# A change to a kernel

A Trainium2 kernel in raw Bass. Each change is traced through the code before it is run; then its result is given, and at the end why.

## The inputs

From the reference program:

~~~python
D_MODEL = 1024
BATCH = 1
SEQ = 256
DEPTH = 4
CHUNK = 64
N_MIXERS = 3
A_HEADS = 16
A_HEAD_DIM = D_MODEL // A_HEADS
A_LEFT_CHUNKS = 8
A_BAND = (A_LEFT_CHUNKS + 1) * CHUNK
A_REL_CLIP = 128
B_HEADS = 4
B_KEY_DIM = D_MODEL // 2
B_VAL_DIM = D_MODEL
B_HK = B_KEY_DIM // B_HEADS
B_HV = B_VAL_DIM // B_HEADS
B_GATE_RANK = 16
B_GATE_TAU = 16.0
C_HEADS = 8
C_HEAD_DIM = D_MODEL // (2 * C_HEADS)
C_Q_BLOCK = 128
T5_BUCKETS = 32
T5_MAX_DIST = 128
FFN_HIDDEN = ((8 * D_MODEL + 3 * 256 - 1) // (3 * 256)) * 256
DN_ALPHA = (2.0 * DEPTH) ** 0.25
DN_BETA = (8.0 * DEPTH) ** -0.25
N_A = (DEPTH + 2) // 3
N_B = (DEPTH + 1) // 3
N_C = DEPTH // 3
LN_EPS = 1e-5
RMS_EPS = 1e-6
DEPTH_2 = 1
N_MEM = 256
A_HEADS_2 = 8
A_HEAD_DIM_2 = 64
A_WIDTH = A_HEADS_2 * A_HEAD_DIM_2
IDX_HEADS = 8
IDX_DIM = 64
TOPK_MAX = 256
Q_BLOCK = 128
CONV_WIDTH = 512
CONV_K = 3
X_HEADS = 4
X_HEAD_DIM = D_MODEL // X_HEADS
D_FF = 2816
ROPE_THETA = 10000.0
EPS = 1e-6
_drawn_inputs = setup_inputs
def setup_inputs(seed=0):
    out = dict(first_inputs(seed))
    for name, value in second_inputs(seed + 1).items():
        if name != "x":
            out[name + "_2"] = value
    return out
def setup_inputs(seed=0):
    import zlib
    import numpy as np
    out = dict(_drawn_inputs(seed))
    spreads = {}
    factors = {'a_rel_bias': 4.552,
     'b_b_g': 3.72,
     'b_g_norm': 6.476,
     'c_lam_q2': 3.849,
     'c_lam_k2': 2.903,
     'c_g_norm': 7.308,
     'ffn2_pre_g_2': 2.928,
     'ffn2_post_g_2': 4.27}
    for name, (base, spread) in spreads.items():
        noise = np.random.default_rng([zlib.crc32(name.encode()), seed]).standard_normal(out[name].shape)
        drawn = base * np.exp(spread * noise) if base else spread * noise
        out[name] = __import__('jax').numpy.asarray(drawn.astype(out[name].dtype))
    for name, factor in factors.items():
        out[name] = (out[name] * factor).astype(out[name].dtype)
    return out
~~~

## The kernel

This version passes the check below. Parts that the changes do not touch are left out, as marked.

~~~python
import math
from contextlib import ExitStack
import numpy as np
import concourse.bass as bass
from concourse import mybir
F32 = mybir.dt.float32
F32R = mybir.dt.float32r
ALU = mybir.AluOpType
ACT = mybir.ActivationFunctionType
AX = mybir.AxisListType
P = 128
D = 1024
S = 256
NB = S // P
KD = D // P
CH = 64
# ... lines 17 to 21 left out
MASKED = -1e30
TAKEN = -3e38
TOPK = 64
A_CLIP = 128
A_TAB = 2 * A_CLIP + 1
A_H = 16
C_H = 8
T5_N = 32
REL = 2 * S
UNIT = 2048
RAW_SLOTS = 3
SPLIT_SLOTS = 4
class Engine:
    def __init__(self, sem, name):
        self.sem, self.name, self.count, self.seen, self.program = sem, name, 0, {}, []
    def wait(self, after):
        for sem, value in after:
            key = sem.name
            if self.seen.get(key, 0) < value:
                self.seen[key] = value
                self.program.append((None, sem, value))
    def do(self, make, after=()):
        self.wait(after)
        self.count += 1
        self.program.append((make, self.sem, 1))
        return (self.sem, self.count)
    def quiet(self, make, after=()):
        self.wait(after)
        self.program.append((make, None, 0))
    def dma(self, sem, value, out, in_, after=()):
        self.wait(after)
        self.program.append((lambda e: e.dma_start(out, in_), sem, 16))
        return (sem, value)
    def emit(self, e):
        for make, sem, n in self.program:
            if make is None:
                e.wait_ge(sem, n)
            elif sem is None:
                make(e)
            else:
                make(e).then_inc(sem, n)
def build_program(nc, ins, out, stop=None):
    with ExitStack() as ctx:
        def semaphore(name):
            return ctx.enter_context(nc.semaphore(name))
        def sbuf(name, shape, dt=F32, scope=None):
# ... lines 68 to 72 left out
        sp = Engine(semaphore("sp_unused"), "sp")
# ... lines 74 to 78 left out
        xT = [sbuf("xT_hi", [P, KD, S], F32R), sbuf("xT_lo", [P, KD, S], F32R)]
# ... lines 80 to 84 left out
        bank = [ctx.enter_context(nc.psum_tensor(f"bank{i}", [P, 1024], F32)) for i in range(4)]
        def half(i):
            return bank[i // 2][:, 512 * (i % 2):512 * (i % 2) + 512]
        bank_free = [[] for _ in range(8)]
        one_shot = [0]
        def load(engine, name, out_ap, in_ap, after=()):
            one_shot[0] += 1
            return engine.dma(semaphore(f"dma_{name}"), 16, out_ap, in_ap, after)
# ... lines 93 to 101 left out
        st = Stream()
        def issue_load():
# ... lines 104 to 106 left out
            sp.dma(raw_sem[n % RAW_SLOTS], 16 * (n // RAW_SLOTS + 1), dst, src,
                   st.split_done.get(n - RAW_SLOTS, ()))
            st.loaded += 1
        def issue_split():
# ... lines 111 to 117 left out
            lo = dve.do(lambda e: e.tensor_tensor(l, r, h.bitcast(F32), ALU.subtract), [arrived, hi, *free])
# ... lines 119 to 122 left out
        def pump(limit=SPLIT_SLOTS):
            while limit and st.split < len(units) and st.split < st.used + SPLIT_SLOTS:
                issue_split()
                limit -= 1
        def take(tiles, cols):
            n = st.used
            assert units[n][1:] == (tiles, cols), (n, units[n], tiles, cols)
            while st.split <= n:
                issue_split()
            parts = [x[n % SPLIT_SLOTS][:, 0:tiles * cols].rearrange("p (t c) -> p t c", c=cols) for x in (w_hi, w_lo)]
            st.used += 1
            return n, parts, st.split_done[n]
        PASSES = ((0, 0), (0, 1), (1, 0))
        def halves_F(aT, k0, tiles, cols, psum, ready, evacuate, pumps=2):
            held = []
            def step(m):
                if m == 0:
                    held.extend(take(tiles, cols))
                n, w, split = held
                after = [*split, *ready()]
                for t in range(tiles):
                    for i, (wi, ai) in enumerate(PASSES):
                        o, lhsT, rhs = psum[:, m, :], w[wi][:, t, m * P:(m + 1) * P], aT[ai][:, k0 + t, :]
                        start, stop = t == 0 and i == 0, t == tiles - 1 and i == 2
                        make = (lambda e, o=o, lhsT=lhsT, rhs=rhs, start=start, stop=stop:
                                e.matmul(o, lhsT, rhs, start=start, stop=stop))
                        if stop and m == cols // P - 1:
                            token = pe.do(make, after)
                        else:
                            pe.quiet(make, after)
                if m == cols // P - 1:
                    st.freed[n] = token
                    evacuate(token)
                    pump(pumps)
            return [lambda m=m: step(m) for m in range(cols // P)]
        def products_F(aT, k0, tiles, count, ready, evacuate, first_bank=0):
            steps = []
            for c in range(count):
                r = (first_bank + c) % 4
                ps = half(r).rearrange("p (m n) -> p m n", n=S)
                def done(token, c=c, r=r, ps=ps):
                    bank_free[r] = evacuate(c, ps, token)
                steps += halves_F(aT, k0, tiles, 256, ps, lambda r=r: [*ready, *bank_free[r]], done)
            return steps
        def rows_T(b, aT, unit, k0, tiles, cols, psum, first, last, after, halves=None):
            n, w, split = unit
            for c in (range((cols + 511) // 512) if halves is None else halves):
                width = min(512, cols - 512 * c)
                for t in range(tiles):
                    for i, (ai, wi) in enumerate(PASSES):
                        o = psum[c][:, 0:width]
                        lhsT = aT[ai][:, k0 + t, b * P:(b + 1) * P]
                        rhs = w[wi][:, t, 512 * c:512 * c + width]
                        start, stop = first and t == 0 and i == 0, last and t == tiles - 1 and i == 2
                        make = (lambda e, o=o, lhsT=lhsT, rhs=rhs, start=start, stop=stop:
                                e.matmul(o, lhsT, rhs, start=start, stop=stop))
                        if t == tiles - 1 and i == 2:
                            token = pe.do(make, [*split, *after])
                        else:
                            pe.quiet(make, [*split, *after])
            return token
        def opening_T(aT, steps, psums, ready, banks_ready, second):
            held = []
            done = []
            for s, step in enumerate(steps):
                held.append(take(*step[1:]))
                token = rows_T(0, aT, held[s], *step, psums[0], s == 0, s == len(steps) - 1, [*ready, *banks_ready(0)])
                if s == len(steps) - 2:
                    ready_1 = second()
            done.append(token)
            for s, step in enumerate(steps):
                token = rows_T(1, aT, held[s], *step, psums[1], s == 0, s == len(steps) - 1, [*ready_1, *banks_ready(1)])
                st.freed[held[s][0]] = token
# ... lines 196 to 232 stand in the diff
            t = dve.do(lambda e: e.tensor_scalar(col, col, factor * k, eps * k, ALU.mult, ALU.add), [token])
            return pool.do(lambda e: e.tensor_tensor(col, col, minus_half[:, 0:w], ALU.pow), [t, half_ready])
        def sum_of_squares(col, src, scratch, after):
            return act.do(lambda e: e.activation(scratch, src, ACT.Square, accum_out=col), after)
        def split_activation(hi, lo, src, after, free):
            a = act.do(lambda e: e.activation(hi, src, ACT.Copy), [*after, *free])
            b = dve.do(lambda e: e.tensor_tensor(lo, src, hi.bitcast(F32), ALU.subtract), [*after, a, *free])
            return [a, b]
        def to_feature_major(src, block, dst, ready, free, tiles=KD, t0=0, gain=None, banks=(4, 5), defer=None):
            if defer is not None:
                return lambda: to_feature_major(src, block, dst, ready, free, tiles, t0, gain, banks)
            tokens = []
            for q in range(0, tiles, 4):
                k = min(4, tiles - q)
                bk = banks[(q // 4) % len(banks)]
# ... lines 248 to 277 left out
        def units_cols_F(w, c0, n, rows=D):
            for c in range(n):
                unit_F(w, 0, rows, c0 + c * 256, 256)
        def units_rows_T(w, rows, c0=0, cols=D):
# ... lines 282 to 294 left out
        def plan():
# ... lines 296 to 324 left out
            units_rows_T(ins["xattn_w_o_2"][0], D)
            units_ffn(ins["ffn2_w1_2"][0], 0, ins["ffn2_w3_2"][0], 0, ins["ffn2_w2_2"][0])
        plan()
        for _ in range(RAW_SLOTS):
            issue_load()
        gain_free = [[], []]
# ... lines 331 to 340 stand in the diff
            pre_gain[name] = (t[:, :], [token])
        ext_dram = {"a0": nc.dram_tensor("ext_a0", [A_H, REL], F32, kind="Internal").ap(),
                    "a1": nc.dram_tensor("ext_a1", [A_H, REL], F32, kind="Internal").ap(),
                    "c": nc.dram_tensor("ext_c", [C_H, REL], F32, kind="Internal").ap()}
        ext_ready = {}
        def bias_rows():
            flat = work[:, :, :].rearrange("p b d -> p (b d)")
            sel_a = flat[:, 0:3 * REL].rearrange("p (t n) -> p t n", n=REL)
            sel_c = gain_g[0:T5_N, REL:2 * REL]
            ext = {"a0": flat[0:A_H, 3 * REL:4 * REL], "a1": gain_g[0:A_H, 0:REL], "c": gain_b[0:C_H, 0:REL]}
# ... lines 351 to 364 stand in the diff
                    if key == "c":
                        t = pe.do(lambda e, ps=ps: e.matmul(ps[0:C_H, :], tab_c, sel_c, start=True, stop=True), [*ready[key], *bank_free[4 + j]])
                    else:
                        for k, rows in enumerate((P, P, 1)):
                            t = pe.do(lambda e, ps=ps, j=j, k=k, rows=rows: e.matmul(
                                ps[0:A_H, :], tab_a[j][0:rows, k, :], sel_a[0:rows, k, :], start=k == 0, stop=k == 2),
                                [*ready[key], *bank_free[4 + j]])
# ... lines 372 to 378 stand in the diff
            tokens = []
            for b in range(NB):
                nk = P * (b + 1)
# ... lines 382 to 392 stand in the diff
        work_free = [[], []]
        stats_free = [[], []]
        resid_read = [[], []]
        xT_free = [[], []]
        xT_ready = [[], []]
        acc_T = [[half(2 * b + c) for c in range(2)] for b in range(NB)]
        def acc_ready(b):
            return [*bank_free[2 * b], *bank_free[2 * b + 1]]
        def steps_T(rows, cols=D, k0=0):
            tiles = UNIT // cols
# ... lines 403 to 408 stand in the diff
            def hand_on(self, b):
                if self.to_xT:
                    src, token = self.next_input[b]
                    xT_ready[b] = to_feature_major(src, b, xT, token, xT_free[b], gain=self.gain)
                    (resid_read if self.gain is None else work_free)[b] = list(xT_ready[b])
        class LayerNorm(Norm):
            gain = None
# ... lines 416 to 454 left out
        class PostNorm(Norm):
            def __init__(self, name, factor, then):
                self.g = load_gain(0, name, ins[name][0])
                self.factor, self.sq, self.next_input = factor, [[], []], [None, None]
                self.to_xT = then is not None
                self.gain = pre_gain[then] if then else None
            def gather(self, b, c, done):
                sl = slice(512 * c, 512 * c + 512)
                self.sq[b].append(sum_of_squares(stats[:, b, c:c + 1], half(self.banks + 2 * b + c), work[:, b, sl], [done, *work_free[b], *stats_free[b]]))
            def finish(self, b):
                row, wk, s = resid[:, b, :], work[:, b, :], stats[:, b, :]
                t = dve.do(lambda e: e.tensor_tensor(s[:, 2:3], s[:, 0:1], s[:, 1:2], ALU.add), self.sq[b])
                r = rsqrt_of(s[:, 2:3], t, RMS_EPS, 1.0 / D, scale=self.factor)
                parts, fin = [], []
                for c in range(2):
                    sl = slice(512 * c, 512 * c + 512)
                    t = dve.do(lambda e, sl=sl, c=c: e.scalar_tensor_tensor(wk[:, sl], half(self.banks + 2 * b + c), s[:, 2:3], gain_g[:, sl],
                                                                           op0=ALU.mult, op1=ALU.mult), [r, self.g, *self.sq[b]])
                    bank_free[self.banks + 2 * b + c] = [t]
                    parts.append(t)
                    fin.append(dve.do(lambda e, sl=sl: e.tensor_tensor(row[:, sl], row[:, sl], wk[:, sl], ALU.add),
                                      [t, *resid_token[b], *resid_read[b]]))
                stats_free[b] = gain_free[0] = parts
                work_free[b] = resid_token[b] = fin
                if self.to_xT:
                    self.next_input[b] = (wk, pre_norm(resid, b, fin))
# ... lines 481 to 560 left out
        def transpose_p(soft, r, slots, nkb, src, ready, banks, backwards=False):
# ... lines 562 to 582 left out
        def interleaved(jobs, score, transpose, values, fill):
            score(0)
            fill(-1, 1)
            for n in range(jobs):
                transpose(n)
                if n + 1 < jobs:
                    score(n + 1)
                fill(n, 0)
                values(n)
                fill(n, 1)
        def groups_qkv(name, arena_free, before, scope, after_v):
# ... lines 594 to 610 left out
            def evac(c, ps, token):
                g, dst = c // 2, (qT, kT)[c % 2][:, (c // 2) % 2, :, :]
                free = [token, *arena_free, *(qk_free[g - 2] if g >= 2 else [])]
                if c % 2 == 0:
                    u = [act.do(lambda e, d=d, b=b: e.activation(d, ps[:, :, b * P:(b + 1) * P], ACT.Copy), free)
                         for b, d in enumerate(queries_backwards(dst))]
                else:
                    u = [act.do(lambda e: e.activation(dst, ps, ACT.Copy), free)]
                qk_ready[g] += u
                if c == 7:
                    xT_free[0] = xT_free[1] = [token]
# ... lines 622 to 637 stand in the diff
            bias = sbuf(f"{name}_bias", [P, A_H, 3 * P], scope=scope)
            soft = Soft(name, scope)
            aT = [sbuf(f"{name}_oT_hi", [P, KD, S], F32R, scope), sbuf(f"{name}_oT_lo", [P, KD, S], F32R, scope)]
            order = [(lambda dst, g=g, e=e: dst[:, 4 * g + 2 * e:4 * g + 2 * e + 2, :], 4 * g + e, [[2 * REL, 2]])
# ... lines 642 to 650 stand in the diff
                after_v = lambda: None
            qT, kT, v, vt, steps, qk_ready, qk_free = groups_qkv(name, arena_free, before, scope, after_v)
            a_tokens = [[[], []] for _ in range(4)]
            jobs = [(g, b) for g in range(A_H // 4) for b in range(NB)]
            ready = {}
            def score(n):
                g, b = jobs[n]
                r, nk = n % 2, P * (b + 1)
# ... lines 659 to 677 left out
            def values(n):
# ... lines 679 to 689 left out
                cols = slice(b * P, (b + 1) * P)
                a_tokens[g][b] = bank_free[6] = split_activation(aT[0][:, 2 * g:2 * g + 2, cols], aT[1][:, 2 * g:2 * g + 2, cols],
                                                                 ps, [t], arena_free)
            attention_and_out(steps, score, transpose, values, aT, a_tokens, norm)
            scope.close()
# ... lines 695 to 712 stand in the diff
            scope = ExitStack()
            qT = sbuf("b_qT", [P, H, S], scope=scope)
            kT = sbuf("b_kT", [P, H, S], scope=scope)
# ... lines 716 to 720 left out
            keep = sbuf("b_keep", [P, S], scope=scope)
# ... lines 722 to 724 left out
            g1 = sbuf("b_g1", [P, KD, 16], scope=scope)
            g2 = sbuf("b_g2", [16, 512], scope=scope)
            bg = sbuf("b_bg", [P, H], scope=scope)
# ... lines 728 to 739 stand in the diff
                return xT_ready[1]
            done, _ = opening_T(xT, steps_T(D), acc_T, xT_ready[0], acc_ready, second)
            x_all = both(xT_ready)
            xf_ready = dve.do(lambda e: e.tensor_tensor(xf, xT[0][:, :, :].bitcast(F32), xT[1][:, :, :].bitcast(F32), ALU.add),
                              [*x_all, *both(work_free)])
            vt = []
            for b in range(NB):
                for c in range(2):
                    t = act.do(lambda e, b=b, c=c: e.activation(v[:, b, 512 * c:512 * c + 512], acc_T[b][c], ACT.Copy), [done[b], *arena_free])
                    bank_free[2 * b + c] = [t]
                    vt.append(t)
            kt_ready = []
            def evac_k(c, ps, token):
# ... lines 753 to 773 stand in the diff
                    zt = [dve.do(lambda e, h=h: e.tensor_scalar(z[:, h, :], bank[3][:, 256 * h:256 * h + 256],
                                                                bg[:, h:h + 1], None, ALU.add), [t, bg_ready, *arena_free]) for h in range(H)]
                    bank_free[6] = bank_free[7] = zt
                    t = dve.do(lambda e: e.scalar_tensor_tensor(t1[:, :, :], z[:, :, :], -1.0, z[:, :, :], op0=ALU.mult, op1=ALU.max), [*zt, *arena_free])
# ... lines 778 to 794 left out
            def evac_q(c, ps, token):
                u = act.do(lambda e: e.activation(qT[:, 2 * c:2 * c + 2, :], ps, ACT.Copy, scale=P ** -0.5), [token, *arena_free])
                qt_ready.append(u)
                return [u]
            rt = []
            for b in range(NB):
                for c in range(2):
# ... lines 802 to 807 stand in the diff
                ps = half(bk).rearrange("p (h n) -> p h n", n=P)
                for h in range(H):
                    u = pe.do(lambda e, h=h, b=b, ps=ps: e.transpose(ps[:, h, :], kT[:, h, b * P:(b + 1) * P], ident[:, :]),
                              [kdt, *bank_free[bk]])
# ... lines 812 to 819 stand in the diff
                kv = bank[2 + n % 2]
                bks = (4 + 2 * (n % 2), 5 + 2 * (n % 2))
                new = []
                for h in range(H):
                    t = pe.do(lambda e, h=h: e.matmul(kv[:, 256 * h:256 * h + 256], kd[rows, b, h, :], v[rows, b, 256 * h:256 * h + 256],
                                                      start=True, stop=True), [*kd_tokens, *vt, *bank_free[bks[0]], *bank_free[bks[1]]])
# ... lines 826 to 874 left out
        class XTNorm:
            def __init__(self, norm):
                self.norm = norm
            def gather(self, b, c, done):
                xT_free[b] = [done]
                self.norm.banks = self.banks
                self.norm.gather(b, c, done)
            def finish(self, b):
                self.norm.finish(b)
            def hand_on(self, b):
                self.norm.hand_on(b)
        def mixer_c(i, arena_free, before, norm):
# ... lines 887 to 890 left out
            aT = [sbuf("c_oT_hi", [P, KD, S], F32R, scope), sbuf("c_oT_lo", [P, KD, S], F32R, scope)]
# ... lines 892 to 895 left out
            lam = sbuf("c_lam", [P, 8], scope=scope)
            gn = sbuf("c_gn", [P, P], scope=scope)
            order = [(lambda dst, g=g: dst[:, 4 * g:4 * g + 4, :], 4 * g, [[REL, 4]]) for g in range(2)]
# ... lines 899 to 905 stand in the diff
            def after_v():
                t = dve.do(lambda e: e.tensor_tensor(lam4[:, 0:3:2, :], lam4[:, 0:3:2, :], lam4[:, 1:4:2, :], ALU.mult), lr)
                t = dve.do(lambda e: e.reduce_sum(lam[:, 0:2], lam4[:, 0:3:2, :], AX.X), [t, *arena_free])
# ... lines 909 to 911 left out
            qT, kT, v, vt, steps, qk_ready, qk_free = groups_qkv("c", arena_free, before, scope, after_v)
            a_tokens = [[[], []] for _ in range(4)]
            jobs = [(g, b) for g in range(4) for b in range(NB)]
            ready, normed = {}, {}
            o_free, cst_free = [[], []], [[], []]
            def score(n):
                g, b = jobs[n]
                r, nk = n % 2, P * (b + 1)
# ... lines 920 to 977 left out
        def mixer_dsa(arena_free, before, norm, then):
            H = 8
# ... lines 980 to 983 left out
            cs = arr("cos_sin", [P, NB, 64])
            causal = arr("causal", [P, NB, S])
# ... lines 986 to 988 left out
            score, left, mask = arr("score", [P, S]), arr("left", [P, S]), arr("mask", [P, NB, S])
            soft = Soft("d", scope)
            aT = [arr("oT_hi", [P, 4, S], F32R), arr("oT_lo", [P, 4, S], F32R)]
            relu = soft.p[:, 1]
            top8 = arr("top8", [P, 8])
            cw = arr("conv_w", [P, 4, 3])
            flat = proj2[:, :, :].rearrange("p b n -> p (b n)")
            gb, zc = [flat[:, 4 * S * n:4 * S * (n + 1)].rearrange("p (t n) -> p t n", n=S) for n in range(2)]
# ... lines 997 to 1006 stand in the diff
            done, _ = opening_T(xT, steps_T(D), acc_T, xT_ready[0], acc_ready, second)
            u_all = both(xT_ready)
            unit = take(KD, 200)
            d2 = [rows_T(b, xT, unit, 0, KD, 200, [half(4 + b)], True, True, [*u_all, *bank_free[4 + b]]) for b in range(NB)]
            st.freed[unit[0]] = d2[1]
# ... lines 1012 to 1045 left out
            def fill(k):
                for _ in range(k):
                    if f_steps:
                        f_steps.pop(0)()
# ... lines 1050 to 1178 left out
            for step in products_F(aT, 0, 4, 4, a_tokens, evac_a) + products_F(xT, 4, 4, 4, bT, evac_b):
                step()
            merged = []
            for c in range(4):
                sl = slice(2 * c, 2 * c + 2)
# ... lines 1184 to 1191 stand in the diff
                arr = lambda name, shape, dt=F32: sbuf(f"x_{name}", shape, dt, self.scope)
                self.mem = arr("mem", [P, NB, D])
                self.mT = [arr("memT_hi", [P, KD, S], F32R), arr("memT_lo", [P, KD, S], F32R)]
                self.qT, self.kT, self.v = arr("qT", [P, KD, S]), arr("kT", [P, KD, S]), arr("v", [P, NB, D])
                self.soft = Soft("x", self.scope)
# ... lines 1197 to 1210 stand in the diff
                def evac_to(dst):
                    def evac(c, ps, t):
                        u = act.do(lambda e: e.activation(dst[:, 2 * c:2 * c + 2, :], ps, ACT.Copy), [t, *free])
                        qk.append(u)
                        return [u]
                    return evac
# ... lines 1217 to 1219 left out
                vt = []
                done, _ = opening_T(mT, steps_T(D), acc_T, self.m_ready, acc_ready, lambda: self.m_ready)
                for b in range(NB):
                    for c in range(2):
# ... lines 1224 to 1237 stand in the diff
                        o = half(4)[:, 256 * q:256 * q + 256]
                        for k in range(2):
                            t = pe.do(lambda e, o=o, k=k, h=h: e.matmul(o, qT[:, 2 * h + k, b * P:(b + 1) * P], kT[:, 2 * h + k, :],
                                                                        start=k == 0, stop=k == 1), [*qk, *bank_free[4]])
                    src = half(4).rearrange("p (s k) -> p s k", k=256)
                    t = dve.do(lambda e: e.tensor_scalar(soft.p[:, r, 0:2, :], src, 256 ** -0.5, None, ALU.mult), [t, *free, *soft.p_free[r]])
                    bank_free[4] = [t]
                    rc, ex = softmax(soft, r, 2, S, [t], [])
                    ready[n] = normalise(soft, r, 2, S, rc, ex)
                def transpose(n):
# ... lines 1248 to 1274 stand in the diff
        def run_layers():
            norm = Input()
# ... lines 1277 to 1283 stand in the diff
                    mixer_a(i // 3, free, norm, new)
                elif i == 1:
                    mixer_b(free, norm, new)
                else:
                    mixer_c(i, free, norm, new)
                norm = new
# ... lines 1290 to 1301 stand in the diff
            new = PostNorm("mix_post_g_2", 1.0, "xattn_pre_g_2")
# ... lines 1303 to 1310 stand in the diff
                return
            new = PostNorm("xattn_post_g_2", 1.0, "ffn2_pre_g_2")
            cross[0].run(norm, new)
# ... lines 1314 to 1320 stand in the diff
            def gather(self, *args):
                self.norm = self.norm or self.make()
                self.norm.banks = self.banks
# ... lines 1324 to 1330 left out
        sp.wait(stores)
        if stop is not None:
            for n in range(RAW_SLOTS):
                cnt = len([u for u in range(st.loaded) if u % RAW_SLOTS == n])
                sp.wait([(raw_sem[n], 16 * cnt)])
# ... lines 1336 to 1356 left out
    causal = np.where(np.arange(S)[None, :] <= np.arange(S)[:, None], 0, MASKED).astype(f)
# ... lines 1358 to 1375 left out
    ins = {n: nc.dram_tensor(n, a.shape, mybir.dt.from_np(a.dtype), kind="ExternalInput").ap() for n, a in arrays.items()}
# ... lines 1377 to 1380 left out
~~~

## The check

Each version is built for the chip and then run in the instruction-level simulator with its race detector on. The run must end, and the outputs must be finite and agree with the reference within bounds. A version can fail by a data race, a semaphore race, a deadlock, NaN or inf, wrong values, a read of memory that it has not written, or a refusal by the build. The simulator fills memory that was never written with NaN and refuses most reads of bytes that still belong to an earlier tile.

## Change 1, to the kernel above

~~~diff
--- before.py
+++ after.py
@@ -196,37 +196,51 @@
                 pump(1)
             done.append(token)
             return done, ready_1
-        def closing_T(aT, steps, ready, norm, tail=3, first=True, banks=0):
+        released = [[]]
+        def closing_T(aT, steps, ready, norm, tail=3, banks=0, started=(), midway=None):
             total = len(steps)
             norm.banks = banks
             psums = [[half(banks + 2 * b + c) for c in range(2)] for b in range(NB)]
             def go(b, unit, s, halves=None):
-                bank = [] if s or not first else [*bank_free[banks + 2 * b], *bank_free[banks + 2 * b + 1]]
-                return rows_T(b, aT, unit, *steps[s], psums[b], first and s == 0, s == total - 1, [*ready(s), *bank], halves)
-            for s in range(total - tail):
+                bank = [] if s else [*bank_free[banks + 2 * b], *bank_free[banks + 2 * b + 1]]
+                return rows_T(b, aT, unit, *steps[s], psums[b], s == 0, s == total - 1, [*ready(s), *bank], halves)
+            begun = len(started)
+            for s in range(begun, total - tail):
                 unit = take(*steps[s][1:])
                 for b in range(NB):
                     token = go(b, unit, s)
                 st.freed[unit[0]] = token
                 pump(2)
-            held = [(take(*steps[s][1:]), s) for s in range(total - tail, total)]
+            held = {0: [], 1: []}
+            for s, (unit, blocks) in enumerate(started):
+                for b in blocks:
+                    held[b].append((unit, s))
+            for s in range(max(begun, total - tail), total):
+                unit = take(*steps[s][1:])
+                held[0].append((unit, s))
+                held[1].append((unit, s))
             for c in range(2):
-                for unit, s in held:
+                for unit, s in held[0]:
                     token = go(0, unit, s, [c])
                 norm.gather(0, c, token)
             norm.finish(0)
+            if midway:
+                midway()
             for c in range(2):
-                for k, (unit, s) in enumerate(held):
-                    if c == 1 and k == tail - 1:
+                for k, (unit, s) in enumerate(held[1]):
+                    if c == 1 and k == len(held[1]) - 1:
                         norm.hand_on(0)
                     token = go(1, unit, s, [c])
                     if c == 1:
                         st.freed[unit[0]] = token
-                        if k == 0:
-                            pump(1)
+                if c == 1:
+                    released[0] = everything_before()
+                    pump(1)
                 norm.gather(1, c, token)
             norm.finish(1)
-            pump(2)
+            pump(3)
+        def everything_before():
+            return [(e.sem, e.count) for e in (pe, act, dve, pool) if e.count]
         def rsqrt_of(col, token, eps, factor, scale=1.0):
             w = col.shape[1]
             k = scale ** -2
@@ -331,10 +345,10 @@
         def load_gain(which, name, row, width=D):
             dst = (gain_g, gain_b)[which][:, 0:width]
             src = bass.AP(tensor=row.tensor, offset=row.offset, ap=[[0, P], [1, width]])
-            return load(pool, name, dst, src, gain_free[which])
+            return load(sp, name, dst, src, gain_free[which])
         def vectors(name, width, parts=P):
             t = sbuf(f"cols_{name}", [parts, width])
-            return t, load(pool, f"cols_{name}", t[:, :], ins[name])
+            return t, load(act, f"cols_{name}", t[:, :], ins[name])
         pre_gain = {}
         for name in ("ffn1_pre_g_2", "mix_pre_g_2", "mem_g_2", "xattn_pre_g_2", "ffn2_pre_g_2"):
             t, token = vectors(name, KD)
@@ -351,14 +365,14 @@
             tab_a = [gain_b[:, REL + 48 * j:REL + 48 * j + 48].rearrange("p (t n) -> p t n", n=A_H) for j in range(2)]
             tab_c = gain_b[0:T5_N, REL + 96:REL + 96 + C_H]
             sel_rows, last = ins["c_sel_rel"], A_TAB - 1
-            ready = {"c": [load(pool, "sel_c", sel_c, ins["c_sel_t5"]), load(pool, "tab_c", tab_c, ins["t5_table"])]}
-            sel_a_ready = [load(pool, "sel_a", sel_a[:, 0:2, :], sel_rows[0:last, :].rearrange("(t p) n -> p t n", p=P)),
-                           load(pool, "sel_a_last", sel_a[0:1, 2, :], sel_rows[last:A_TAB, :])]
+            ready = {"c": [load(act, "sel_c", sel_c, ins["c_sel_t5"]), load(act, "tab_c", tab_c, ins["t5_table"])]}
+            sel_a_ready = [load(act, "sel_a", sel_a[:, 0:2, :], sel_rows[0:last, :].rearrange("(t p) n -> p t n", p=P)),
+                           load(act, "sel_a_last", sel_a[0:1, 2, :], sel_rows[last:A_TAB, :])]
             for j in range(2):
                 src = ins["a_rel_bias"][j]
                 ready[f"a{j}"] = [*sel_a_ready,
-                                  load(pool, f"tab_a{j}", tab_a[j][:, 0:2, :], src[0:last, :].rearrange("(t p) n -> p t n", p=P)),
-                                  load(pool, f"tab_a{j}_last", tab_a[j][0:1, 2, :], src[last:A_TAB, :])]
+                                  load(act, f"tab_a{j}", tab_a[j][:, 0:2, :], src[0:last, :].rearrange("(t p) n -> p t n", p=P)),
+                                  load(act, f"tab_a{j}_last", tab_a[j][0:1, 2, :], src[last:A_TAB, :])]
             def products():
                 for j, key in enumerate(("a0", "a1", "c")):
                     ps = half(4 + j)
@@ -372,7 +386,7 @@
                     rows = ext[key].shape[0]
                     c = dve.do(lambda e, key=key, ps=ps, rows=rows: e.tensor_copy(ext[key], ps[0:rows, :]), [t])
                     bank_free[4 + j] = [c]
-                    ext_ready[key] = load(pool, f"ext_{key}", ext_dram[key], ext[key], [c])
+                    ext_ready[key] = load(act, f"ext_{key}", ext_dram[key], ext[key], [c])
                 gain_free[0] = gain_free[1] = work_free[0] = work_free[1] = list(ext_ready.values())
             return products
         def load_bias(name, dst, key, heads, order, after):
@@ -382,11 +396,11 @@
                 for n, (slot_ap, head0, dims) in enumerate(order):
                     src = bass.AP(tensor=ext_dram[key].tensor, offset=head0 * REL + S - b * P - P,
                                   ap=[[1, P], *dims, [1, nk]])
-                    tokens.append(load(act, f"{name}_{b}_{n}", slot_ap(dst)[..., b * P:b * P + nk], src, [ext_ready[key], *after]))
+                    tokens.append(load(sp, f"{name}_{b}_{n}", slot_ap(dst)[..., b * P:b * P + nk], src, [ext_ready[key], *after]))
                     after = ()
             for b in range(NB):
                 c0 = b * P + P * (b + 1) - CH
-                tokens.append(pool.do(lambda e, c0=c0: e.memset(dst[P - CH:P, :, c0:c0 + CH], MASKED), tokens[:]))
+                tokens.append(pool.do(lambda e, c0=c0: e.memset(dst[P - CH:P, :, c0:c0 + CH], MASKED), [*tokens, (pool.sem, pool.count)]))
             return tokens
         out_rows = out.rearrange("o (b p) d -> p (o b) d", p=P)
         resid_token = [[x_ready[b]] for b in range(NB)]
@@ -403,6 +417,7 @@
             return [(k, min(tiles, rows // P - k), cols) for k in range(k0, rows // P, tiles)]
         def both(pair):
             return [*pair[0], *pair[1]]
+        make_bias_rows = bias_rows()
         class Norm:
             to_xT = True
             banks = 0
@@ -622,16 +637,19 @@
                 return u
             steps = products_F(xT, 0, KD, 8, both(xT_ready), evac)
             return qT, kT, v, vt, steps, qk_ready, qk_free
-        def out_fill(aT, a_tokens):
-            held = []
-            def step(b):
-                if b == 0:
-                    held.extend(take(2, D))
-                token = rows_T(b, aT, held, 0, 2, D, acc_T[b], True, False, [*a_tokens[0][0], *a_tokens[0][1], *acc_ready(b)])
-                if b == 1:
-                    st.freed[held[0]] = token
+        def out_fill(aT, a_tokens, plan):
+            started = []
+            def step(s, b):
+                if s == len(started):
+                    started.append((take(2, D), [0, 1]))
+                unit, left = started[s]
+                bank = [] if s else acc_ready(b)
+                token = rows_T(b, aT, unit, 2 * s, 2, D, acc_T[b], s == 0, False, [*both(a_tokens[s]), *bank])
+                left.remove(b)
+                if not left:
+                    st.freed[unit[0]] = token
                     pump(2)
-            return [lambda b=b: step(b) for b in range(NB)]
+            return [lambda s=s, b=b: step(s, b) for s, b in plan], started
         def mixer_a(j, arena_free, before, norm):
             name = f"a{j}"
             scope = ExitStack()
@@ -642,9 +660,8 @@
                      for g in range(A_H // 4) for e in range(2)]
             bias_ready = []
             if j == 0:
-                rows = bias_rows()
                 def after_v():
-                    rows()
+                    make_bias_rows()
                     bias_ready.extend(load_bias(f"{name}_bias", bias, name, A_H, order, arena_free))
             else:
                 bias_ready.extend(load_bias(f"{name}_bias", bias, name, A_H, order, arena_free))
@@ -695,18 +712,15 @@
         def attention_and_out(steps, score, transpose, values, aT, a_tokens, norm):
             for _ in range(6):
                 steps.pop(0)()
-            out_steps = []
+            out_steps, started = out_fill(aT, a_tokens, [(0, 0), (0, 1), (1, 0), (1, 1), (2, 0)])
             def fill(n, place):
-                if not steps and not out_steps and n == 5:
-                    out_steps.extend(out_fill(aT, a_tokens))
-                if n < 5:
-                    if steps and n >= 0:
-                        steps.pop(0)()
-                elif out_steps and place == 0:
+                if 0 <= n < 5:
+                    steps.pop(0)()
+                elif n >= 5 and out_steps:
                     out_steps.pop(0)()
             interleaved(8, score, transpose, values, fill)
             assert not steps and not out_steps
-            closing_T(aT, steps_T(D, k0=2), lambda s: both(a_tokens[s + 1]), norm, first=False)
+            closing_T(aT, steps_T(D), lambda s: both(a_tokens[s]), norm, started=started)
         def mixer_b(arena_free, before, norm):
             H = 4
             NC = S // CH
@@ -728,12 +742,12 @@
             low = sbuf("b_low", [16, S], scope=scope)
             xf = work[:, :, :].rearrange("p b d -> p (b d)").rearrange("p (t n) -> p t n", n=S)
             gn = sbuf("b_gn", [P, 256], scope=scope)
-            g1_ready = load(pool, "b_g1", g1[:, :, :], ins["b_w_g1"][0].rearrange("(t p) n -> p t n", p=P), arena_free)
-            g2_ready = load(pool, "b_g2", g2[:, :], ins["b_w_g2"][0])
-            bg_ready = load(pool, "b_bg", bg[:, :], ins["b_b_g"])
+            g1_ready = load(sp, "b_g1", g1[:, :, :], ins["b_w_g1"][0].rearrange("(t p) n -> p t n", p=P), arena_free)
+            g2_ready = load(sp, "b_g2", g2[:, :], ins["b_w_g2"][0])
+            bg_ready = load(sp, "b_bg", bg[:, :], ins["b_b_g"])
             row = ins["b_g_norm"][0]
-            gn_ready = load(pool, "b_g_norm", gn[:, :], bass.AP(tensor=row.tensor, offset=row.offset, ap=[[0, P], [1, 256]]))
-            m = pool.do(lambda e: e.memset(keep[:, :], 1.0))
+            gn_ready = load(sp, "b_g_norm", gn[:, :], bass.AP(tensor=row.tensor, offset=row.offset, ap=[[0, P], [1, 256]]))
+            m = pool.do(lambda e: e.memset(keep[:, :], 1.0), [*arena_free, (pool.sem, pool.count)])
             keep_ready = pool.do(lambda e: e.memset(keep[:, :].rearrange("p (n c) -> p n c", c=CH)[:, :, 0:1], 0.0), [m])
             def second():
                 before.hand_on(1)
@@ -753,21 +767,25 @@
                 u = act.do(lambda e: e.activation(kT[:, 2 * c:2 * c + 2, :], ps, ACT.Copy), [token, *arena_free])
                 kt_ready.append(u)
                 return [u]
-            for step in products_F(xT, 0, KD, 2, x_all, evac_k):
-                step()
+            k_steps = products_F(xT, 0, KD, 2, x_all, evac_k)
+            k_steps.pop(0)()
+            k_steps.pop(0)()
             for k in range(KD):
                 u = pe.do(lambda e, k=k: e.matmul(half(4)[0:16, 0:S], g1[:, k, :], xf[:, k, :], start=k == 0, stop=k == KD - 1),
                           [xf_ready, g1_ready, *bank_free[4]])
             work_free[0] = work_free[1] = [u]
             lw = dve.do(lambda e: e.tensor_copy(low[:, :], half(4)[0:16, 0:S]), [u, *arena_free])
             bank_free[4] = [lw]
+            k_steps.pop(0)()
+            k_steps.pop(0)()
             r_steps = steps_T(D)
-            for s in range(4):
-                unit = take(*r_steps[s][1:])
-                for b in range(NB):
-                    done[b] = rows_T(b, xT, unit, *r_steps[s], acc_T[b], s == 0, s == 3, [*x_all, *acc_ready(b)])
-                st.freed[unit[0]] = done[1]
-                if s == 0:
+            for s in range(-1, 4):
+                if s >= 0:
+                    unit = take(*r_steps[s][1:])
+                    for b in range(NB):
+                        done[b] = rows_T(b, xT, unit, *r_steps[s], acc_T[b], s == 0, s == 3, [*x_all, *(acc_ready(b) if s == 0 else [])])
+                    st.freed[unit[0]] = done[1]
+                else:
                     for h in range(H):
                         t = pe.do(lambda e, h=h: e.matmul(bank[3][:, 256 * h:256 * h + 256], g2[:, h * P:(h + 1) * P], low[:, :],
                                                           start=True, stop=True), [lw, g2_ready, *bank_free[6], *bank_free[7]])
@@ -802,6 +820,9 @@
                     t = act.do(lambda e, b=b, c=c: e.activation(rs[:, b, 512 * c:512 * c + 512], acc_T[b][c], ACT.Silu), [done[b], *arena_free])
                     bank_free[2 * b + c] = [t]
                     rt.append(t)
+            q_steps = products_F(xT, 0, KD, 2, x_all, evac_q)
+            for _ in range(3):
+                q_steps.pop(0)()
             kd_tokens = []
             for b in range(NB):
                 bk = 4 + b
@@ -812,8 +833,6 @@
                 c = act.do(lambda e, b=b, ps=ps: e.activation(kd[:, b, :, :], ps, ACT.Copy), [u, *arena_free])
                 bank_free[bk] = [c]
                 kd_tokens.append(c)
-            q_steps = products_F(xT, 0, KD, 2, x_all, evac_q)
-            q_steps.pop(0)()
             states, prev, read, outs = {}, [[] for _ in range(H)], [[], []], [[], []]
             def chunk_kv(n):
                 b, rows = n // 2, slice(CH * (n % 2), CH * (n % 2) + CH)
@@ -899,7 +918,7 @@
             bias_ready = load_bias("c_bias", bias, "c", C_H, order, arena_free)
             def broadcast(name, dst, width):
                 row = ins[name][0]
-                return load(pool, name, dst, bass.AP(tensor=row.tensor, offset=row.offset, ap=[[0, P], [1, width]]), arena_free)
+                return load(sp, name, dst, bass.AP(tensor=row.tensor, offset=row.offset, ap=[[0, P], [1, width]]), arena_free)
             gn_ready = broadcast("c_g_norm", gn[:, :], P)
             lr = [broadcast(n, lam4[:, k, :], 64) for k, n in enumerate(("c_lam_q1", "c_lam_k1", "c_lam_q2", "c_lam_k2"))]
             lam_ready = []
@@ -997,10 +1016,10 @@
             gc = arr("conv_pad", [P, 4, S + 2])
             sig = arr("sig_ga", [P, KD, S])
             sigb = work[:, :, :].rearrange("p b d -> p (b d)").rearrange("p (t n) -> p t n", n=S)
-            c_ready = [load(pool, "rope", cs[:, :, :], ins["c_rope"].rearrange("(b p) n -> p b n", p=P), arena_free),
-                       load(pool, "causal", causal[:, :, :], ins["c_causal"].rearrange("(b p) n -> p b n", p=P)),
-                       load(pool, "conv_w", cw[:, :, :], ins["conv_w_2"])]
-            pad = pool.do(lambda e: e.memset(gc[:, :, 0:2], 0.0))
+            c_ready = [load(sp, "rope", cs[:, :, :], ins["c_rope"].rearrange("(b p) n -> p b n", p=P), arena_free),
+                       load(sp, "causal", causal[:, :, :], ins["c_causal"].rearrange("(b p) n -> p b n", p=P)),
+                       load(sp, "conv_w", cw[:, :, :], ins["conv_w_2"])]
+            pad = pool.do(lambda e: e.memset(gc[:, :, 0:2], 0.0), [*arena_free, (pool.sem, pool.count)])
             def second():
                 before.hand_on(1)
                 return xT_ready[1]
@@ -1184,8 +1203,8 @@
                 merged += split_activation(xT[0][:, sl, :], xT[1][:, sl, :], sigb[:, sl, :], [yb[c]], both(xT_free))
             work_free[0] = work_free[1] = merged
             scope.close()
-            then([*everything_before()])
-            closing_T(xT, steps_T(D), lambda s: merged[2 * s:2 * s + 2], XTNorm(norm))
+            midway = then(everything_before())
+            closing_T(xT, steps_T(D), lambda s: merged[2 * s:2 * s + 2], XTNorm(norm), midway=midway)
         class CrossAttention:
             def __init__(self):
                 self.scope = ExitStack()
@@ -1197,14 +1216,18 @@
             def norm_memory(self, arena_free):
                 self.arena_free = arena_free
                 mem, s = self.mem, stats
-                mr = load(act, "mem", mem[:, :, :], ins["mem_2"].rearrange("o (b p) d -> p (o b) d", p=P), arena_free)
-                self.m_ready = []
+                mr = load(sp, "mem", mem[:, :, :], ins["mem_2"].rearrange("o (b p) d -> p (o b) d", p=P), arena_free)
+                self.m_ready, normed = [], []
                 for b in range(NB):
                     col = s[:, b, 16:17]
                     t = sum_of_squares(col, mem[:, b, :], self.v[:, b, :], [mr, *arena_free])
                     r = rsqrt_of(col, t, RMS_EPS, 1.0 / D)
-                    n = dve.do(lambda e, b=b, col=col: e.tensor_scalar(mem[:, b, :], mem[:, b, :], col, None, ALU.mult), [r, t])
-                    self.m_ready += to_feature_major(mem[:, b, :], b, self.mT, [n], arena_free, gain=pre_gain["mem_g_2"])
+                    normed.append(dve.do(lambda e, b=b, col=col: e.tensor_scalar(mem[:, b, :], mem[:, b, :], col, None, ALU.mult), [r, t]))
+                def transposes():
+                    for b in range(NB):
+                        self.m_ready += to_feature_major(mem[:, b, :], b, self.mT, [normed[b]], arena_free,
+                                                         gain=pre_gain["mem_g_2"], banks=(6, 7))
+                return transposes
             def run(self, before, norm):
                 mT, qT, kT, v, soft, free = self.mT, self.qT, self.kT, self.v, self.soft, self.arena_free
                 qk = []
@@ -1224,14 +1247,15 @@
                         t = dve.do(lambda e, b=b, c=c: e.tensor_copy(v[:, b, 512 * c:512 * c + 512], acc_T[b][c]), [done[b], *free])
                         bank_free[2 * b + c] = [t]
                         vt.append(t)
-                q_steps = products_F(xT, 0, KD, 4, both(xT_ready), evac_to(qT))
-                for step in q_steps:
-                    step()
-                xT_free[0] = xT_free[1] = [(pe.sem, pe.count)]
-                jobs = [(b, g) for b in range(NB) for g in range(2)]
-                ready, tokens = {}, []
+                xa = both(xT_ready)
+                q_steps = products_F(xT, 0, KD, 4, xa, evac_to(qT))
+                for _ in range(4):
+                    q_steps.pop(0)()
+                aT, mT_free = mT, [(pe.sem, pe.count)]
+                jobs = [(g, b) for g in range(2) for b in range(NB)]
+                ready, a_tokens = {}, [[[], []] for _ in range(2)]
                 def score(n):
-                    b, g = jobs[n]
+                    g, b = jobs[n]
                     r = n % 2
                     for q in range(2):
                         h = 2 * g + q
@@ -1248,27 +1272,33 @@
                     ready[n], tp = transpose_p(soft, n % 2, 2, 2, soft.p[:, n % 2], ready[n], (6, 7))
                     soft.p_free[n % 2] = [tp]
                 def values(n):
-                    b, g = jobs[n]
+                    g, b = jobs[n]
                     r = n % 2
-                    bk = r
                     for q in range(2):
                         h = 2 * g + q
                         for d in range(2):
-                            o = half(bk)[:, (2 * q + d) * P:(2 * q + d + 1) * P]
+                            o = half(5)[:, (2 * q + d) * P:(2 * q + d + 1) * P]
                             for kb in range(2):
                                 t = pe.do(lambda e, o=o, kb=kb, h=h, d=d, q=q: e.matmul(
                                     o, v[:, kb, 256 * h + d * P:256 * h + (d + 1) * P], soft.pT[:, r, kb, q, :],
-                                    start=kb == 0, stop=kb == 1), [*ready[n], *vt, *bank_free[bk]])
+                                    start=kb == 0, stop=kb == 1), [*ready[n], *vt, *bank_free[5]])
                     soft.pT_free[r] = [t]
-                    ps = half(bk).rearrange("p (t n) -> p t n", n=P)
+                    ps = half(5).rearrange("p (t n) -> p t n", n=P)
                     cols, tl = slice(b * P, (b + 1) * P), slice(4 * g, 4 * g + 4)
-                    bank_free[bk] = split_activation(xT[0][:, tl, cols], xT[1][:, tl, cols], ps, [t], both(xT_free))
-                    tokens.extend(bank_free[bk])
-                interleaved(4, score, transpose, values, lambda n, place: None)
-                closing_T(xT, steps_T(D), lambda s: tokens, XTNorm(norm))
+                    a_tokens[g][b] = bank_free[5] = split_activation(aT[0][:, tl, cols], aT[1][:, tl, cols], ps, [t], mT_free)
+                out_steps, started = out_fill(aT, [a_tokens[s // 2] for s in range(4)], [(0, 0), (0, 1), (1, 0)])
+                def fill(n, place):
+                    if n < 0 or n == 0:
+                        q_steps.pop(0)()
+                    elif q_steps:
+                        q_steps.pop(0)()
+                    elif out_steps and n >= 2:
+                        out_steps.pop(0)()
+                interleaved(4, score, transpose, values, fill)
+                assert not q_steps and not out_steps
+                xT_free[0] = xT_free[1] = [(pe.sem, pe.count)]
+                closing_T(aT, steps_T(D), lambda s: both(a_tokens[s // 2]), norm, started=started)
                 self.scope.close()
-        def everything_before():
-            return [(e.sem, e.count) for e in (pe, act, dve, pool) if e.count]
         class Input(Norm):
             gain = None
             next_input = [(resid[:, b, :], [x_ready[b]]) for b in range(NB)]
@@ -1277,7 +1307,7 @@
             norm.hand_on(0)
             for i in range(DEPTH):
                 new = LayerNorm("ln1", i) if i else None
-                free = everything_before()
+                free = released[0]
                 if i == 0:
                     new = LazyNorm(lambda: LayerNorm("ln1", 0))
                 if i % 3 == 0:
@@ -1290,12 +1320,12 @@
                 if stop == 2 * i:
                     return
                 new = LayerNorm("ln2", i, then="ffn1_pre_g_2" if i == DEPTH - 1 else None)
-                ffn(f"ffn{i}", norm, everything_before(), new)
+                ffn(f"ffn{i}", norm, released[0], new)
                 norm = new
                 if stop == 2 * i + 1:
                     return
             new = PostNorm("ffn1_post_g_2", 0.5, "mix_pre_g_2")
-            ffn("ffn_x1", norm, everything_before(), new)
+            ffn("ffn_x1", norm, released[0], new)
             norm = new
             if stop == 8:
                 return
@@ -1303,8 +1333,8 @@
             cross = []
             def then(free):
                 cross.append(CrossAttention())
-                cross[0].norm_memory(free)
-            mixer_dsa(everything_before(), norm, new, then)
+                return cross[0].norm_memory(free)
+            mixer_dsa(released[0], norm, new, then)
             norm = new
             if stop == 9:
                 cross[0].scope.close()
@@ -1314,7 +1344,7 @@
             norm = new
             if stop == 10:
                 return
-            ffn("ffn_x2", norm, everything_before(), PostNorm("ffn2_post_g_2", 0.5, None))
+            ffn("ffn_x2", norm, released[0], PostNorm("ffn2_post_g_2", 0.5, None))
         class LazyNorm:
             def __init__(self, make):
                 self.make, self.norm = make, None
~~~

### Trace

1. The diff, hunk by hunk.
- `closing_T`: `first` goes. `started`, `midway` and per-block `held` lists arrive, and `released[0]` is snapshotted after the last matmul. Touches weight slots and PSUM halves 0-3 (or `banks`+0..3).
- `load_gain` moves to sp, and `vectors`, the `bias_rows` loads and the `ext_*` stores move to act. `load_bias` moves to sp, and its memset also waits on the pool count.
- `make_bias_rows` is created before the layers.
- `out_fill` takes a plan of (s, b). `attention_and_out` uses five such steps.
- `mixer_b`: loads on sp, K steps split around the gate matmuls, gate product before the r units, three q steps popped early.
- `mixer_c` and `mixer_dsa`: loads on sp, pad memset with waits, `midway` passed on.
- `CrossAttention`: memory transposes deferred to banks 6, 7. Q steps are interleaved, jobs run g-major, values use bank 5, and the output goes into `mT`.
- `run_layers`: `released[0]` replaces `everything_before()`.

2. Can moving DMAs between queues close a cycle? `Engine.wait` takes tokens already returned by earlier Python calls, or counts already emitted, such as `(pe.sem, pe.count)`. Every wait therefore points backwards in emission order, so no cycle is possible among the printed lines.

3. Is `released[0]` too early for the next arena? It is taken after `token = go(1, unit, s, [c])` for c=1 over all of `held[1]`, so PE's last read of `aT` is counted. `rows_T` ends in a counted `pe.do`. What follows for a `PostNorm`, apart from the pumps of weight units, is `gather(1, 1)` and `finish(1)`, which touch `work`, `stats`, `resid`, `gain_g`, `minus_half` and PSUM. `LayerNorm.finish` is left out. At i=0 the list is empty and the arena has had no printed user. Nothing printed fails.

4. `bias_rows()` at start: the loads write `work`, `gain_g` and `gain_b`. `Input` has `gain = None` and reads `resid`. The first `LayerNorm` is built lazily at the first `gather`, after `products()` has set `gain_free` and `work_free`. Closed.

5. `attention_and_out`: `products_F(..., 8, ...)` gives 16 steps. Six are popped, and n=0..4 pops two each, 10 in all. The five out steps run at fill(5,0), (5,1), (6,0), (6,1), (7,0). Plan entry (2,0) needs `a_tokens[2]`, jobs 4 and 5, whose values are emitted by n=5. Entry (0,0) needs jobs 0 and 1. Closed.

6. `closing_T` there: `begun`=3, total 4, tail 3. `range(3, 1)` is empty. `held[0]` = [(unit 3)], and `held[1]` = [(unit 2), (unit 3)], as `started[2]` still lists block 1. Start is raised only at s=0 and stop at s=3. A split four units on needs `freed[n-4]`. The pump now runs after the whole loop for c=1, when all are freed. Closed.

7. `mixer_b`: K steps number 4, popped 2 and 2. The gate product in bank[3] waits for `bank_free[6]` and `bank_free[7]`. Q has 4 steps on halves 0 and 1, three popped after the `rs` evacuations, whose tokens sit in `bank_free`. The consumer of the remaining step is among the left-out lines, so nothing is claimed about it.

8. `mixer_dsa` into `midway`: the transposes use banks 6 and 7 while `closing_T` holds halves 0-3, and `hand_on(0)` uses (4, 5). `self.m_ready` is filled during the closing, before `run` reads it. Closed.

9. `CrossAttention.run`, reuse of `mT`: `mT_free` is PE's count after four q steps. Those are two whole units, so the last matmul is counted, and the V product that reads `mT` precedes it. The split writes wait on it. Closed.

10. Are all q features evacuated before the scores read them? `q_steps = products_F(xT, 0, KD, 4, ...)` gives 4 × 2 = 8 steps. Unit c is evacuated only on its second step, by `if m == cols // P - 1: ... evacuate(token)`, into `dst[:, 2 * c:2 * c + 2, :]`. Steps 1-4 cover c=0,1, so `qT[:, 0:4]`. Steps 5-6 cover c=2, `qT[:, 4:6]`. Steps 7-8 cover c=3, `qT[:, 6:8]`.

11. Running `interleaved(4, ...)` by hand, 4 steps done beforehand:
- `score(0)`: job (g=0, b=0), h=0,1, reads `qT` 0..3. Ready.
- `fill(-1, 1)`: step 5.
- n=0: `transpose(0)`. `score(1)`: job (0, 1), h=0,1. Ready. `fill(0, 0)`: step 6, c=2 evacuated. `values(0)`. `fill(0, 1)`: step 7, c=3 with m=0, no evacuation.
- n=1: `transpose(1)`, then `score(2)`, job (1, 0), h=2 and 3.
- `fill(1, 0)`: step 8, c=3 evacuated, after `score(2)`.

12. What `score(2)` reads: `qT[:, 2 * h + k, b * P:(b + 1) * P]` with h=3 gives tiles 6 and 7, columns 0-127. Its waits are `[*qk, *bank_free[4]]`, and `qk` holds only tokens appended so far, with none for c=3. Could another instruction have written tiles 6-7? `self.qT` comes from `arr("qT", [P, KD, S])`. The printed writers go through `evac_to`, and only `evac_to(qT)` names it. The scratch squares go to `self.v`, not `qT`. So no write under that name precedes the read.

13. Could timing rescue it? Step 8's matmuls sit after `score(2)` in PE's program, and the Skill page "TensorE: Matmul & The Clock Gate" states that MATMULs start and end in program order. The ScalarE copy for c=3 waits for step 8's token, hence after the read. The read precedes the write on every schedule. That also makes it ordered, not a race: it is a read of bytes not yet written for this tensor, still unwritten or holding an earlier arena tile.

14. Remaining fills: fill(1,1) does nothing, fill(2,0), (2,1) and (3,0) take the three out steps, and the assertion holds. The build is not stopped by it. `a_tokens[s // 2]` for s=0,1 is group 0, complete by then.

15. Weighing: steps 2-9 close on the printed lines, save for the stated omissions. The certain fault is `score(2)` in cross attention, which reads `qT` tiles 6-7 one q step before their evacuation. The simulator should refuse that read, or see NaN from it, as memory not written by this tile. The forecast is a read of unwritten or stale memory, with NaN as the less likely label.

Verdict before the run: it reads memory that it has not written, or goes out of bounds (chance of passing: 3 in 100).

### Result

The version read memory that it had not written, or went out of bounds.

~~~text
RuntimeError: Attempt to read data for sbuf tensor x_qT (id: 125) accessed memory that's potentially conflicting with
  - d_kk (line 68, 
~~~

## Trying a fix

Steps 10 to 13 found this fault. The message, cut after "(line 68, ", names x_qT (id: 125): score(2) reads tiles 6 and 7 before the eighth q step evacuates them. One more q step must precede `score(2)`, and here it is put ahead of the jobs; the printed attention_and_out counts need no mending.

~~~diff
--- before.py
+++ after.py
@@ -1250,5 +1250,5 @@
                 xa = both(xT_ready)
                 q_steps = products_F(xT, 0, KD, 4, xa, evac_to(qT))
-                for _ in range(4):
+                for _ in range(5):
                     q_steps.pop(0)()
                 aT, mT_free = mT, [(pe.sem, pe.count)]
~~~

Five steps beforehand leave one for fill(-1, 1) and two for job 0, so c=3 is evacuated and its token is in qk before score(2). Step 5 adds only uncounted matmuls on xT, so mT_free still covers every read of mT. The three output steps keep their places and the assertion holds. Weight order is unchanged. The remaining risk is a fault later in cross attention or in ffn_x2 that this refusal hid. Chance of passing: 85 in 100.

The patched version passed the check.

The run confirms that with five q steps ahead of the jobs the read of `qT` follows its evacuation, and that no later fault was hidden; the patched version was not run on a chip. The patch cures the fault and keeps the interleave. It gives up one q step as filler: that step now runs ahead of `score(0)`, and both fills of job 1 are empty. The printed code shows no other place to mend.

## Why change 1 failed

The deciding rule is the emission order of the code: a wait list holds only tokens appended so far, so `qk` cannot cover a copy emitted later. The checker refuses most reads of bytes that still belong to an earlier tile, this one among them. Before the change, `for step in q_steps:` ran all the q steps ahead of the jobs. A chip would be harmed: the TensorE page states that matmuls start and end in program order, so head 3 of block 0 gets wrong values (not run).

The trace in hindsight. The verdict before the run was right. Steps 10 to 12 decided it, by the pop count, and they hold. The message settles what step 13 left open, "still unwritten or holding an earlier arena tile": the conflict that it lists, before it is cut, is with `d_kk`, another tile than `x_qT`. Steps 3, 6 and 7 rested partly on left-out lines: `LayerNorm.finish`, the body of `issue_split`, and the use of the last q step in `mixer_b`. The patched version keeps the code of those steps, so its pass clears them in the simulator only.

To carry over. When a product that fills a tensor unit by unit is interleaved with its consumers, count the steps popped before each consumer against the step that evacuates the highest tile it reads. A wait list built from tokens appended so far does not cover a unit not yet emitted.
